# A change to a kernel

A Trainium2 kernel in raw Bass. Each change is traced through the code before it is run; then its result is given, and at the end why.

## The inputs

From the reference program:

~~~python
D_MODEL = 2048
BATCH = 1
SEQ = 256
DEPTH = 1
S5_WIDTH = D_MODEL // 2
S5_GROUP = 16
S5_GROUPS = S5_WIDTH // S5_GROUP
S5_STATE = 64
S5_DT_MIN = 0.001
S5_DT_MAX = 0.1
DN_HEADS = 8
DN_DK = 128
DN_DV = 128
DN_QK_WIDTH = DN_HEADS * DN_DK
DN_V_WIDTH = DN_HEADS * DN_DV
DN_CONV = 4
DN_CHUNK = 64
DN_DT_MIN = 0.001
DN_DT_MAX = 0.1
FFN_DIM = 5632
FFN_CONV = 3
NORM_EPS = 1e-6
OFF_U = S5_WIDTH
OFF_QKV = OFF_U + 2 * DN_QK_WIDTH + DN_V_WIDTH
OFF_Z = OFF_QKV + DN_V_WIDTH
OFF_BETA = OFF_Z + DN_HEADS
OFF_ALPHA = OFF_BETA + DN_HEADS
OFF_GS = OFF_ALPHA + D_MODEL
N_IN = OFF_GS + D_MODEL
SPLITS = [OFF_U, OFF_QKV, OFF_Z, OFF_BETA, OFF_ALPHA, OFF_GS]
GRID_W = 64
CTX_LEN = 256
D_MIX = D_MODEL
D_ATTN = D_MIX // 2
D_RWKV = D_MIX - D_ATTN
HEAD_DIM = 64
N_HEADS_A = D_ATTN // HEAD_DIM
N_KV_HEADS = 4
GQA_GROUP = N_HEADS_A // N_KV_HEADS
WINDOW = 128
BLOCK = 128
BAND = BLOCK + 2 * WINDOW
ROPE_BASE = 10000.0
RWKV_HEAD = 64
N_HEADS_R = D_RWKV // RWKV_HEAD
def setup_inputs(seed=0):
    out = dict(first_inputs(seed))
    for name, value in second_inputs(seed + 1).items():
        if name != "x":
            out[name + "_2"] = value
    return out
def setup_inputs(seed=0):
    import zlib
    import numpy as np
    out = dict(_drawn_inputs(seed))
    spreads = {}
    factors = {'mix_norm_w': 4.271,
     's5_log_dt': 38.352,
     's5_a_re': 64.0,
     's5_a_im': 38.128,
     's5_b_re': 52.584,
     's5_b_im': 54.912,
     's5_c_re': 53.32,
     's5_c_im': 53.736,
     'dn_norm_w': 8.0,
     'ffn_norm_w': 3.855,
     'final_norm_w': 2.742,
     'ada_b_2': 2.781,
     'norm1_g_2': 5.249,
     'norm2_g_2': 26.113,
     'attn_sink_2': 8.0,
     'w_up_2': 13.557,
     'k_k_2': 200.0,
     'k_a_2': 5.173,
     'lnx_g_2': 172.43,
     'lnx_b_2': 200.0,
     'w0_2': 3.664}
    for name, (base, spread) in spreads.items():
        noise = np.random.default_rng([zlib.crc32(name.encode()), seed]).standard_normal(out[name].shape)
        drawn = base * np.exp(spread * noise) if base else spread * noise
        out[name] = jnp.asarray(drawn.astype(out[name].dtype))
    for name, factor in factors.items():
        out[name] = (out[name] * factor).astype(out[name].dtype)
    return out
~~~

## The kernel

This version passes the check below. Parts that the changes do not touch are left out, as marked.

~~~python
import concourse.bass as bass
from concourse import mybir
from contextlib import ExitStack, contextmanager
import numpy as np
F32 = mybir.dt.float32
F32R = mybir.dt.float32r
U32 = mybir.dt.uint32
ALU = mybir.AluOpType
ACT = mybir.ActivationFunctionType
AX = mybir.AxisListType
ds = bass.ds
P = 128
# ... lines 13 to 30 left out
class Steps:
    def __init__(self, sem, names):
        self.sem, self.names, self.k = sem, names, 0
    def did(self, name):
        assert self.names[self.k % len(self.names)] == name, (self.names[self.k % len(self.names)], name)
        self.k += 1
        return self.sem
    def at(self, i, name):
        return self.sem, i * len(self.names) + (self.names.index(name) + 1)
    def before(self, i, bodies=1):
        return self.sem, i * (bodies * len(self.names))
# ... lines 42 to 60 left out
COL, _c0 = {}, 0
for _n, _c in PARAMS:
    COL[_n] = _c0
    _c0 += _c
NPAR = _c0
def program(nc, d):
    ctx = ExitStack()
    with ctx:
        base = (nc.sbuf_base + 63) // 64 * 64
        def sb(name, shape, offset, dt=F32):
            return nc.alloc_sbuf_tensor_at(name, [P] + list(shape), dt, offset=base + int(offset * KB))
        def sem(name):
            return ctx.enter_context(nc.semaphore(name))
        def steps(name, names):
            return Steps(sem(name), names.split())
# ... lines 76 to 79 left out
        par = sb("par", [NPAR], 80)
# ... lines 81 to 91 left out
        H0, A0, TMP = 87.75, 119.75, 191.75
# ... lines 93 to 95 left out
        def pcol(name, n=0, width=1):
            return par[:, COL[name] + n:COL[name] + n + width]
# ... lines 98 to 158 left out
        pa = [ctx.enter_context(nc.psum_tensor(f"pa{n}", [P, 512], F32)) for n in range(4)]
# ... lines 160 to 230 left out
        def norm_act(act, n, x=x):
            for q in range(4):
                act.activation(hf[:, 4 * q:4 * q + 4, :], x[:, 4 * q:4 * q + 4, :], ACT.Square)\
                   .then_inc(na.did(f"sq{q}"), 1)
            act.wait_ge(*nv.at(n, "var"))
            act.activation(rstd[:], var[:], ACT.Sqrt).then_inc(na.did("sqrt"), 1)
        def norm_pe(pe, n):
            for q in range(4):
                pe.wait_ge(*na.at(n, f"sq{q}"))
                for t in range(4 * q, 4 * q + 4):
                    mm = pe.matmul(pa[0][:, 0:T], ones[:], hf[:, t, :], start=t == 0, stop=t == KD - 1)
            mm.then_inc(np_.did("sum"), 1)
        def norm_dve(dve, n, w, out, x=x):
            dve.wait_ge(*np_.at(n, "sum"))
            dve.tensor_scalar(var[:], pa[0][:, 0:T], 1.0 / D, EPS, ALU.mult, ALU.add)\
               .then_inc(nv.did("var"), 1)
            dve.wait_ge(*na.at(n, "sqrt"))
            dve.reciprocal(rstd[:], rstd[:]).then_inc(nv.did("rec"), 1)
            dve.wait_ge(*nv.at(n, "rec"))
# ... lines 250 to 279 left out
        def settle(eng):
            eng.sem_inc(settled, 1)
# ... lines 282 to 314 left out
        mrg_v, mrg_a, mrg_lo = steps("mrg_v", "sum"), sem("mrg_hi"), sem("mrg_lo")
# ... lines 316 to 369 left out
        def s5_coef_act(act):
            act.activation(s_w[:, 0, :], pcol("log_dt", 0, 32), ACT.Exp).then_inc(s5ca.did("dt"), 1)
# ... lines 372 to 375 left out
            act.activation(s_w[:, 7, :], s_w[:, 3, :], ACT.Sin, scale=0.5).then_inc(s5ca.did("half"), 1)
# ... lines 377 to 408 left out
        def s5_pool(pool):
            with pool.Fori(0, 8) as i:
                pool.wait_ge(*s5p.before(i))
                settle(pool)
                pool.dma_start(s_bt[:], d["s5_b"][ds(i, 1)].rearrange("a p r n -> p (a r) n")).then_inc(s5_in, 16)
                pool.wait_ge(*s5v.before(i))
                settle(pool)
                pool.dma_start(s_ct[:], d["s5_c"][ds(i, 1)].rearrange("a p q r n -> p (a q) r n")).then_inc(s5_ct_in, 16)
        def s5_act(act):
            with act.Fori(0, 8) as i:
                act.wait_ge(*s5v.before(i))
                act.wait_ge(*s5p.before(i))
                settle(act)
                act.activation(s_u[:], u[:, ds(i, 1), :], ACT.Copy).then_inc(s5a.did("u"), 1)
                for q in range(4):
                    b = q % 2
                    act.wait_ge(*s5v.at(i, f"f2_{q}"))
                    act.wait_ge(*(s5v.at(i, f"x1_{q - 2}") if q >= 2 else s5v.before(i)))
# ... lines 427 to 430 left out
                    act.wait_ge(*(s5a.at(i, f"cos_{q - 1}") if q else s5a.before(i)))
                    act.activation(s_hs[:], s_fr[:, b, :], ACT.Sin, scale=PI_IN).then_inc(s5a.did(f"hs_{q}"), 1)
# ... lines 433 to 443 left out
        def s5_dve(dve):
            def turns(i, q):
                th = s_w[:, 5, ds(i * 4 + q, 1)]
                dve.wait_ge(*(s5v.at(i, f"f2_{q - 1}") if q else s5v.before(i)))
# ... lines 448 to 451 left out
                dve.wait_ge(*(s5a.at(i, f"hs_{q - 2}") if q >= 2 else s5a.before(i)))
                dve.scalar_tensor_tensor(s_fr[:, q % 2, :], s_io[:], th, s_rd[:], ALU.mult, ALU.subtract)\
                   .then_inc(s5v.did(f"f2_{q}"), 1)
            with dve.Fori(0, 8) as i:
                turns(i, 0)
                dve.wait_ge(s5_ct_in, i * 16 + 16)
                for q in range(4):
# ... lines 459 to 466 left out
                    dve.wait_ge(*s5p.before(i))
# ... lines 468 to 489 left out
                    dve.wait_ge(*(s5p.at(i, f"y_{q - 2}") if q >= 2 else s5p.before(i)))
# ... lines 491 to 496 left out
                dve.wait_ge(*s5a.before(i))
                dve.scalar_tensor_tensor(s_y[:], s_u[:], par[:, ds(i + COL["s5_d"], 1)], pa[2][:, 0:T],
                                         ALU.mult, ALU.add).then_inc(s5v.did("y"), 1)
        def s5_pe(pe):
            def readout(i, q):
                pe.wait_ge(*s5v.at(i, f"x2_{q}"))
                if q == 0:
                    pe.wait_ge(*s5v.before(i))
# ... lines 505 to 507 left out
            with pe.Fori(0, 8) as i:
                pe.wait_ge(*s5a.at(i, "u"))
                pe.wait_ge(s5_in, i * 16 + 16)
                for q in range(4):
                    r = slice(32 * q, 32 * q + 32)
                    pe.wait_ge(*(s5v.at(i, f"v1_{q - 2}") if q >= 2 else s5v.before(i)))
# ... lines 514 to 524 left out
        def unit_act(act, n, base_t):
            with act.Fori(0, 4) as i:
                act.wait_ge(*l2v.before(i + 4 * n))
                settle(act)
                act.activation(d_sq[:], qkv[:, ds(i * 2 + base_t, 2), :], ACT.Square).then_inc(l2a.did("sq"), 1)
                act.wait_ge(*l2v.at(i + 4 * n, "eps"))
                act.activation(d_rn[:], d_rn[:], ACT.Sqrt).then_inc(l2a.did("sqrt"), 1)
                if n == 0:
                    ada_act(act, i + 16, 0)
        def unit_pe(pe, n):
            with pe.Fori(0, 4) as i:
                pe.wait_ge(*l2a.at(i + 4 * n, "sq"))
                pe.wait_ge(*l2v.before(i + 4 * n))
                pe.matmul(pa[0][:], ones[:], d_sq[:], start=True, stop=True).then_inc(l2p.did("sum"), 1)
# ... lines 539 to 542 left out
        def unit_dve(dve, n, base_t, scale):
            with dve.Fori(0, 4) as i:
                j = i + 4 * n
                dve.wait_ge(*l2p.at(j, "sum"))
                dve.tensor_scalar(d_rn[:], pa[0][:].rearrange("p (a t) -> p a t", a=2), EPS, scale,
                                  ALU.add, ALU.mult).then_inc(l2v.did("eps"), 1)
                dve.wait_ge(*l2a.at(j, "sqrt"))
                dve.reciprocal(d_rn[:], d_rn[:]).then_inc(l2v.did("rec"), 1)
                dve.wait_ge(*l2v.at(j, "rec"))
# ... lines 552 to 554 left out
        def rows_act(act):
# ... lines 556 to 560 left out
            act.activation(d_el[H8, 0, 0:1], pcol("a_log")[H8], ACT.Exp).then_inc(rwa.did("ea"), 1)
# ... lines 562 to 649 left out
        def dn_act(act):
            with act.Fori(0, 4) as i:
                act.wait_ge(*dnv.before(i))
# ... lines 653 to 658 left out
                act.wait_ge(*dnp.at(i, "vt"))
                settle(act)
                for a in range(2):
                    for t in range(2):
                        m = a * 2 + t
                        last = act.activation(d_bv[:, m, :], pa[3][:, m * P:m * P + P], ACT.Copy,
                                              scale=d_cols[:, t, 1, ds(i * 2 + a, 1)])
# ... lines 666 to 672 left out
                act.activation(d_qg[:], pa[2][:].rearrange("p (a t) -> p a t", a=2), ACT.Square)\
                   .then_inc(dna.did("sq"), 1)
                act.wait_ge(*dnv.at(i, "var"))
                act.activation(d_kg[:], d_kg[:], ACT.Sqrt).then_inc(dna.did("sqrt"), 1)
                ada_act(act, i + ADA_DN, 1)
        def dn_dve(dve):
            def b2(n):
                return pa[n][:].rearrange("p (a t) -> p a t", a=2)
            with dve.Fori(0, 4) as i:
                dve.wait_ge(*dnv.before(i))
# ... lines 683 to 710 left out
                dve.wait_ge(*dnp.at(i, "kk"))
                dve.tensor_tensor(i_a[:], b4(0), i_a[:], ALU.mult).then_inc(dnv.did("at"), 1)
                dve.tensor_tensor(d_at[:], d_e1[:], bc4(masks[:, 7:8, :]), ALU.mult).then_inc(dnv.did("aqm"), 1)
                dve.wait_ge(*dnv.at(i, "aqm"))
                dve.wait_ge(*dnp.at(i, "kq"))
                dve.tensor_tensor(d_at[:], b4(2), d_at[:], ALU.mult).then_inc(dnv.did("aq"), 1)
                dve.memset(d_s[:], 0.0).then_inc(dnv.did("init"), 1)
                dve.wait_ge(*dnv.at(i, "init"))
# ... lines 719 to 732 left out
                dve.wait_ge(*dnp.at(i, "sum"))
                dve.tensor_scalar(d_kg[:], b2(0), 1.0 / P, EPS, ALU.mult, ALU.add).then_inc(dnv.did("var"), 1)
                dve.wait_ge(*dna.at(i, "sqrt"))
                dve.reciprocal(d_kg[:], d_kg[:]).then_inc(dnv.did("rec"), 1)
                dve.wait_ge(*dnv.at(i, "rec"))
                dve.scalar_tensor_tensor(d_kb[:], b2(2), pcol("dn_norm"), d_kg[:], ALU.mult, ALU.mult)\
# ... lines 739 to 742 left out
        def dn_pe(pe):
# ... lines 744 to 748 left out
            with pe.Fori(0, 4) as i:
# ... lines 750 to 757 left out
                each(lambda a, t, m, s: pe.matmul(pa[0][:, m], d_k[:, a, s], d_kb[:, a, s], start=True, stop=True), "kk")
                pe.wait_ge(*dna.at(i, "q"))
                each(lambda a, t, m, s: pe.matmul(pa[2][:, m], d_k[:, a, s], d_q[:, a, s], start=True, stop=True), "kq")
                pe.wait_ge(*dnv.at(i, "kd"))
                each(lambda a, t, m, s: pe.transpose(pa[3][:, m], d_v[:, a, s], ident[:]), "vt")
                pe.wait_ge(*dnv.at(i, "init"))
                settle(pe)
# ... lines 765 to 768 left out
                for c in range(NCH):
# ... lines 770 to 777 left out
                    settle(pe)
# ... lines 779 to 790 left out
                    ada_chunk_dn(pe, i, c)
                pe.wait_ge(*dna.at(i, "sq"))
                pe.matmul(pa[0][:], ones[:], d_qg[:], start=True, stop=True).then_inc(dnp.did("sum"), 1)
                ada_columns(pe, i + ADA_DN)
        xc = sb("xc", [KD, T], A0 + 32)
# ... lines 796 to 803 stand in the diff
        zr = sb("zr", [8, T], A0)
        q = sb("q", [8, T], A0 + 8)
        ts0 = sb("ts0", [28], A0 + 78)
        t_cos = sb("t_cos", [T], H0)
        t_sin = sb("t_sin", [T], H0 + 1)
# ... lines 809 to 811 left out
        t_s = sb("t_s", [4, T2], H0 + 4.5)
        t_v = sb("t_v", [4, T], H0 + 12.5)
        t_band = sb("t_band", [2, T2], H0 + 16.5)
# ... lines 815 to 819 left out
        k_s, k_a = pair("k_s", [T2], H0, 2), pair("k_a", [T2], H0 + 4, 2)
        k_kd = sb("k_kd", [T2], H0 + 8)
        k_cs = sb("k_cs", [T2], H0 + 10)
        k_gi = sb("k_gi", [T2], H0 + 12)
        k_gp = sb("k_gp", [T2], H0 + 14)
        j_a, j_t = pair("j_a", [4, P], H0, 2), pair("j_t", [4, P], H0 + 4, 2)
        j_tt, j_p = pair("j_tt", [4, P], H0 + 8, 2), pair("j_p", [4, P], H0 + 12, 2)
        k_kk = sb("k_kk", [T2], H0 + 16)
        k_vt = sb("k_vt", [4, P], H0 + 18)
        k_g, k_bh, k_kh = (pair(n, [T2], H0 + o, 2) for n, o in (("k_g", 20), ("k_bh", 24), ("k_kh", 28)))
        R2, R3, R4, RAW = A0 + 16, A0 + 68, A0 + 78.25, 32
        k_ah = pair("k_ah", [T2], R2, 2)
# ... lines 832 to 836 left out
        k_x = sb("k_x", [T], R2 + 13)
        k_bo = sb("k_bo", [T], R2 + 14)
        k_ln = sb("k_ln", [T], R2 + 15)
        k_masks = sb("k_masks", [10, P], R3)
        k_bd = sb("k_bd", [P], R3 + 5)
# ... lines 842 to 847 stand in the diff
        o_lo = sb("o_lo", [KD, T], H0 + 16, F32R)
        def order(e):
            return range(NCH) if e == 0 else range(NCH - 1, -1, -1)
        xc_in = sem("xc_in")
        mix_set = sem("mix_set")
        att_in, rwk_in = sem("att_in"), sem("rwk_in")
        k_up_in, k_gate_in = sem("k_up_in"), sem("k_gate_in")
        rop = steps("rope_pe", "rot")
        rov = steps("rope_dve", "sin cos add")
        vtp, vta = sem("att_v_pe"), sem("att_v_act")
        ata = steps("att_act", "q p0 p1 p2 p3 e t0 t1 t2 t3 o")
        atv = steps("att_dve", "s0 s1 s2 s3 m0 m1 m2 m3 c n d den r g0 g1 g2 g3")
        atp = steps("att_pe", "s0 s1 s2 s3 t0 t1 t2 t3 o")
        low_a = sem("low_act")
# ... lines 862 to 887 stand in the diff
        def mix_scales(dve, link, row, scale, g):
            link(dve.scalar_tensor_tensor(nscale[:, row, :], scale, 1.0, pcol(g, 0, KD), ALU.add, ALU.mult))
        def project2(pe):
            def piece(rnd, k, o, half, wide, turn):
                tiles = [(s, half * 8 + s) for s in range(8)]
# ... lines 893 to 897 left out
                for n, (s, t) in enumerate(tiles):
                    hi, lo = (w[:, k % 4, s * P:s * P + P] for w in (w_hi, w_lo))
                    for w, ctx_in, lat_in, last in ((lo, hc_hi, h_hi, False), (hi, hc_lo, h_lo, False),
# ... lines 901 to 905 left out
                        mm = pe.matmul(po[o % 4][:, T:T2], w, lat_in[:, t, :], start=False, stop=end,
# ... lines 907 to 916 left out
        def shifted(dve, out, src, n, wide, at, inc):
# ... lines 918 to 925 left out
            dve.scalar_tensor_tensor(out[P0 + a], src[P0 + b], par[:, ds_of(COL["ts_prev"], n)], out[P0 + a],
                                     ALU.mult, ALU.add).then_inc(shift_sum, 1)
            dve.wait_ge(shift_sum, at + 2)
            dve.scalar_tensor_tensor(out[P0 + b], src[P0 + a], par[:, ds_of(COL["ts_next"], n)], out[P0 + b],
# ... lines 930 to 933 left out
        def rope_pe(pe, n0, tile, count):
            for j in range(count):
                pe.wait_ge(*rov.before(n0 + j))
# ... lines 937 to 958 left out
        def att_pe(pe, g):
            with pe.Fori(0, 4) as i:
                b = i + 4 * g
                pe.wait_ge(*ata.at(b, "q"))
                pe.wait_ge(*atv.before(b))
# ... lines 964 to 982 left out
        def att_act(act, g):
            with act.Fori(0, 4) as i:
                b = i + 4 * g
                act.wait_ge(*ata.before(b))
# ... lines 987 to 1000 left out
        def att_dve(dve, g):
            with dve.Fori(0, 4) as i:
# ... lines 1003 to 1005 left out
                dve.wait_ge(*ata.before(b))
# ... lines 1007 to 1020 left out
                dve.reciprocal(st[2], st[2]).then_inc(atv.did("r"), 1)
# ... lines 1022 to 1025 left out
        def ffn_up_act(act, phase, f, round_act):
            def body(i, rnd, k):
# ... lines 1028 to 1035 left out
                if k % 4 == 3:
                    act.wait_ge(ff_prod, j + (KF * f + 1))
                    settle(act)
                    act.activation(f_hi[:, ds(j, 1), :], conv_v[:], ACT.Copy).then_inc(ff_hi, 1)
            round_act(act, phase, 22, body)
        def ffn_up_dve(dve, phase, f, round_dve, conv):
            def body(i, rnd, k):
                o, j = k // 2, i * 2 + k // 4
                w = lambda n: par[:, ds(i * 4 + (COL["ffn_conv"] + 88 * n + o), 1)]
# ... lines 1045 to 1097 left out
        def rk_pool(pool):
# ... lines 1099 to 1103 left out
            with pool.Fori(1, 8) as j:
                pool.wait_ge(*rkp.at(j - 1, "a1"))
                settle(pool)
                load(j, 0, k_up_in)
                pool.wait_ge(*rkp.before(j))
                settle(pool)
                load(j, 2, k_gate_in)
        def rk_act(act):
            with act.Fori(0, 8) as j:
# ... lines 1113 to 1120 stand in the diff
                    then(act.activation(k_s[e][:], bank[e][0][:], ACT.Sigmoid, bias=par[:, ds(j + (COL["w0"] + 8 * e), 1)]),
                         f"s{e}")
                    act.wait_ge(*rkp.at(j, f"a{e}"))
                    settle(act)
                    then(act.activation(k_a[e][:], bank[e][1][:], ACT.Sigmoid, bias=par[:, ds(j + (COL["a0"] + 8 * e), 1)]),
                         f"a{e}")
                act.wait_ge(*rkp.at(j, "vt"))
                then(act.activation(k_vt[:], b4(3), ACT.Copy), "vt")
                for e in range(2):
                    act.wait_ge(*rkv.at(j, f"sm{e}"))
                    then(act.activation(k_g[e][:], k_cs[:], ACT.Exp, scale=-DECAY), f"g{e}")
                    then(act.activation(k_gi[:], k_cs[:], ACT.Exp, scale=DECAY), f"gi{e}")
                    then(act.activation(k_gp[:], k_gp[:], ACT.Exp, scale=-DECAY), f"gp{e}")
                    act.wait_ge(*rkp.at(j, f"bt{e}"))
                    then(act.activation(k_bt[e][:], quarters(bank[e][2]), ACT.Copy), f"bt{e}")
                    act.wait_ge(*rkp.at(j, f"kt{e}"))
                    then(act.activation(k_kt[e][:], quarters(bank[e][3]), ACT.Copy), f"kt{e}")
                for x in "cl":
                    for e in range(2):
                        act.wait_ge(*rkp.at(j, f"nv{e}{x}"))
                        act.activation(k_nv[e][:], bank[e][1][:, 0:T].rearrange("p (n c) -> p n c", n=2), ACT.Copy)\
                           .then_inc(rka.did(f"nv{e}{x}"), 1)
                    for s in range(NCH):
                        for e in range(2):
                            c = order(e)[s]
# ... lines 1146 to 1157 stand in the diff
                    ins.then_inc(rkv.did(name), 1)
                    dve.wait_ge(*rkv.at(j, name))
                def signal(ins, name):
                    ins.then_inc(rkv.did(name), 1)
                def scale(name, e=0):
                    return par[:, ds(j + (COL[name] + 8 * e), 1)]
                def tile(v, lat=False):
# ... lines 1165 to 1178 stand in the diff
                        dve.wait_ge(*rka.at(j, "gi0"))
                    s, b = (k_s[e][:], k_cs[:]) if e == 0 else (k_s[e][:, ::-1], k_cs[:, ::-1])
                    then(dve.tensor_tensor_scan(b, k_rst[:], s, 0.0, ALU.mult, ALU.add), f"cs{e}")
                    signal(dve.tensor_tensor(k_gp[:], k_cs[:], k_s[e][:], ALU.subtract), f"sm{e}")
                    dve.wait_ge(*rka.at(j, f"a{e}"))
                    then(dve.tensor_scalar(k_kd[:], k_a[e][:], 1.0, scale("k_a"), ALU.subtract, ALU.mult), f"t{e}")
                    then(dve.scalar_tensor_tensor(k_kd[:], k_kd[:], 1.0, tile(zk), ALU.add, ALU.mult), f"kd{e}")
                    then(dve.tensor_tensor(k_bh[e][:], k_kk[:], k_a[e][:], ALU.mult), f"b0{e}")
                    dve.wait_ge(*rka.at(j, f"gp{e}"))
                    signal(dve.tensor_tensor(k_bh[e][:], k_bh[e][:], k_gi[:], ALU.mult), f"b1{e}")
                    signal(dve.tensor_tensor(k_kh[e][:], k_kd[:], k_gi[:], ALU.mult), f"kh{e}")
                    signal(dve.tensor_tensor(k_ah[e][:], k_kk[:], k_gp[:], ALU.mult), f"ah{e}")
                    bo = k_bo if e == 0 else k_x
                    then(dve.scalar_tensor_tensor(bo[:], k_kd[:, T:T2], scale("r_k"), tile(zr), ALU.mult, ALU.mult), f"bo{e}")
                then(dve.tensor_tensor(k_bo[:], k_bo[:], k_x[:], ALU.add), "bo2")
                for x in "cl":
                    for e in range(2):
                        m = 6 + 2 * e
                        dve.wait_ge(*rkp.at(j, f"im{e}{x}"))
                        signal(dve.tensor_tensor(j_a[e][:], quarters(bank[e][0]), bc4(k_masks[:, 6:7, :]), ALU.mult),
                               f"im{e}{x}")
                        dve.wait_ge(*rkp.at(j, f"nt{e}{x}"))
                        signal(dve.tensor_tensor(k_nt[e][:], quarters(bank[e][1]), bc4(k_masks[:, m:m + 1, :]), ALU.mult),
                               f"nt{e}{x}")
                        if x == "l":
                            m = bc4(k_masks[:, m + 1:m + 2, :])
                            dve.wait_ge(*rkp.at(j, f"ab{e}{x}"))
                            signal(dve.tensor_tensor(k_ab[e][:], quarters(bank[e][2]), m, ALU.mult), f"ab{e}{x}")
                            dve.wait_ge(*rkp.at(j, f"ak{e}{x}"))
                            signal(dve.tensor_tensor(k_ak[e][:], quarters(bank[e][3]), m, ALU.mult), f"ak{e}{x}")
                    if x == "c":
                        dve.memset(k_S[0][:], 0.0)
# ... lines 1211 to 1216 stand in the diff
                            c = order(e)[s]
                            r, n = half(c % 2), c // 2
                            dve.wait_ge(*rkp.at(j, f"ks{e}{x}{c}"))
                            dve.wait_ge(*rka.at(j, f"nv{e}{x}"))
                            signal(dve.tensor_tensor(k_ur[e][r], k_nv[e][r, n, :], bank[e][0][r, 0:P], ALU.subtract),
                                   f"ur{e}{x}{c}")
                        for e in range(2):
                            c = order(e)[s]
                            end = off(x) + c * C + (C - 1 if e == 0 else 0)
                            g = k_g[e][:, end:end + 1]
                            dve.wait_ge(*rkp.at(j, f"st{e}{x}{c}"))
                            then(dve.scalar_tensor_tensor(k_st[e][:], bank[e][3][:, 0:P], g, k_bd[:], ALU.mult, ALU.mult),
                                 f"sa{e}{x}{c}")
# ... lines 1230 to 1235 stand in the diff
                then(dve.tensor_tensor(k_y[:], po[2][:, 0:T], k_y[:], ALU.add), "y1")
                dve.wait_ge(*rkp.at(j, "mean"))
                then(dve.scalar_tensor_tensor(k_y[:], pa[0][:, 0:T], -1.0 / 64, k_y[:], ALU.mult, ALU.add), "yc")
                dve.wait_ge(*rkp.at(j, "var"))
                then(dve.tensor_scalar(k_ln[:], pa[0][:, 0:T], 1.0 / 64, 64e-5, ALU.mult, ALU.add), "eps2")
                dve.wait_ge(*rka.at(j, "sqrt2"))
                then(dve.reciprocal(k_ln[:], k_ln[:]), "rec2")
                then(dve.tensor_tensor(k_y[:], k_y[:], k_ln[:], ALU.mult), "n1")
                then(dve.tensor_scalar(k_y[:], k_y[:], scale("lnx_g"), scale("lnx_b"), ALU.mult, ALU.add), "n2")
                dve.wait_ge(*rkp.at(j, "bonus"))
                then(dve.tensor_tensor(k_x[:], pa[2][:, 0:T], tile(zv, True), ALU.mult), "bv")
                then(dve.tensor_tensor(k_y[:], k_y[:], k_x[:], ALU.add), "add")
                then(dve.tensor_tensor(tile(zr), pa[1][:, 0:T], k_y[:], ALU.mult), "out")
# ... lines 1249 to 1256 stand in the diff
                          .then_inc(rkp.did("sa"[n] + str(e)), 1)
                pe.wait_ge(*rkv.at(j, "vs"))
                for n in range(4):
                    mm = pe.transpose(pa[3][:, n * P:n * P + P], k_bh[1][:, n * P:n * P + P], ident[:])
                mm.then_inc(rkp.did("vt"), 1)
                for e in range(2):
                    pe.wait_ge(*rkv.at(j, f"b1{e}"))
                    for n in range(4):
                        mm = pe.transpose(bank[e][2][:, n * P:n * P + P], k_bh[e][:, n * P:n * P + P], ident[:])
                    mm.then_inc(rkp.did(f"bt{e}"), 1)
                    pe.wait_ge(*rkv.at(j, f"kh{e}"))
                    if e == 0:
                        pe.wait_ge(*rka.at(j, "vt"))
                    for n in range(4):
                        mm = pe.transpose(bank[e][3][:, n * P:n * P + P], k_kh[e][:, n * P:n * P + P], ident[:])
                    mm.then_inc(rkp.did(f"kt{e}"), 1)
                pe.wait_ge(*rkv.at(j, "bo1"))
                pe.wait_ge(*rka.at(j, "kt1"))
                for x in "cl":
                    if x == "l":
                        pe.wait_ge(*rkv.at(j, "rh1"))
                    for a in range(2):
                        for e in range(2):
# ... lines 1280 to 1283 left out
                            if a:
                                pe.wait_ge(*rkp.at(j, f"head{e}{x}"))
                            for out, (name, w, m) in zip(bank[e], products_of):
# ... lines 1287 to 1292 left out
                                if a:
                                    mm.then_inc(rkp.did(f"{name}{e}{x}"), 1)
                            if a == 0:
                                mm.then_inc(rkp.did(f"head{e}{x}"), 1)
                    for e in range(2):
                        pe.wait_ge(*rkv.at(j, f"nt{e}{x}"))
                        for a in range(2):
                            for n in range(2):
                                o = n * P + 64 * a
                                mm = pe.matmul(bank[e][1][:, o:o + 64], k_nt[e][:, 2 * a + n, :],
# ... lines 1303 to 1309 stand in the diff
                    settle(pe)
                    n_inv = j * 2 + (x == "l")
                    invert_pe(pe, n_inv, jinv)
                    for s in range(NCH):
                        for e in range(2):
# ... lines 1315 to 1318 left out
                            else:
                                pe.wait_ge(*rkv.at(j, f"sb{e}{x}{order(e)[s - 1]}"))
                            pe.matmul(bank[e][0][r, 0:P], k_ah[e][:, off(x) + c * C:off(x) + c * C + C], k_S[e][:],
                                      start=True, stop=True).then_inc(rkp.did(f"ks{e}{x}{c}"), 1)
                        for e in range(2):
# ... lines 1324 to 1326 left out
                            pe.wait_ge(*rkv.at(j, f"ur{e}{x}{c}"))
                            settle(pe)
# ... lines 1329 to 1331 left out
                            mm.then_inc(rkp.did(f"u{e}{x}{c}"), 1)
                        for e in range(2):
# ... lines 1334 to 1336 left out
                            pe.wait_ge(*rka.at(j, f"u{e}{x}{c}"))
                            if x == "l":
# ... lines 1339 to 1346 left out
                                mm.then_inc(rkp.did(f"y{e}{x}{c}"), 1)
                            pe.matmul(bank[e][3][:, 0:P], k_bt[e][r, blk, :], k_u[e][r], start=True, stop=False)
                            pe.matmul(bank[e][3][:, 0:P], k_kt[e][r, blk, :], k_vt[r, blk, :], start=False, stop=True)\
                              .then_inc(rkp.did(f"st{e}{x}{c}"), 1)
                pe.wait_ge(*rkv.at(j, "y1"))
                pe.matmul(pa[0][:, 0:T], k_bd[:], k_y[:], start=True, stop=True).then_inc(rkp.did("mean"), 1)
                pe.wait_ge(k_gate_in, j * 16 + 16)
                pe.matmul(pa[1][:, 0:T], k_w[:, 2, :], zg[:, 0, :], start=True, stop=False)
                pe.matmul(pa[1][:, 0:T], k_w[0:32, 3, :], zg[0:32, 1, :], start=False, stop=True)\
                  .then_inc(rkp.did("gate"), 1)
                pe.matmul(pa[2][:, 0:T], k_bd[:], k_bo[:], start=True, stop=True).then_inc(rkp.did("bonus"), 1)
                pe.wait_ge(*rka.at(j, "sq2"))
                pe.matmul(pa[0][:, 0:T], k_bd[:], k_ln[:], start=True, stop=True).then_inc(rkp.did("var"), 1)
        def after_rwkv(sp):
            sp.wait_ge(*rkp.before(8))
            sp.wait_ge(*rka.before(8))
            sp.wait_ge(*rkv.before(8))
# ... lines 1364 to 1371 left out
        def block2_pool(pool):
# ... lines 1373 to 1377 left out
            pool.wait_ge(*ata.before(8))
            pool.wait_ge(*atp.before(8))
            for t, n in ((k_masks, "masks"), (k_bd, "k_bd"), (k_rst, "k_rst")):
                pool.dma_start(t[:], d[n]).then_inc(rwk_in, 16)
            rk_pool(pool)
        def block2_act(act, round_act):
# ... lines 1384 to 1390 left out
            def on_kv(i, rnd, k):
                if k % 2:
                    act.wait_ge(used, rnd * 8 + k + 1)
                    settle(act)
                    act.activation(kv[:, ds(k // 2, 1), :], po[k // 2][:], ACT.Copy).then_inc(free[k // 2], 1)
            def on_q(i, rnd, k):
                if k % 2:
                    act.wait_ge(used, rnd * 8 + k + 1)
                    settle(act)
# ... lines 1400 to 1405 left out
            round_act(act, "w_in2", 2, on_q, 8)
            act.wait_ge(*rov.before(10))
            att_v_act(act)
            att_act(act, 0)
            att_act(act, 1)
# ... lines 1411 to 1416 stand in the diff
                for m in range(2):
                    s = slice(8 * n + 4 * m, 8 * n + 4 * m + 4)
                    act.activation(o_hi[:, s, :], src[:, 4 * m:4 * m + 4, :], ACT.Copy).then_inc(sa.did(f"hi{2 * n + m}"), 1)
            round_act(act, "w_out2", 4, nothing)
            all_freed(act, "ffn_up2")
# ... lines 1422 to 1427 left out
        def block2_dve(dve, round_dve, conv):
# ... lines 1429 to 1439 left out
            link(dve.tensor_tensor(ts0[:], pcol("ts_prev", 0, 28), pcol("ts_next", 0, 28), ALU.add))
            link(dve.tensor_scalar(ts0[:], ts0[:], -1.0, 1.0, ALU.mult, ALU.add))
            def shift_round(dst, n0, base_n, at0, wide=True):
                def body(i, rnd, k):
                    if k % 2:
                        o = k // 2
                        dve.wait_ge(used, rnd * 8 + k + 1)
                        w = T2 if wide else T
# ... lines 1448 to 1451 left out
            def low_round(i, rnd, k):
                if k % 2:
# ... lines 1454 to 1457 left out
                    shifted(dve, out, po[o][:, 0:T2 if o < 2 else T], slice(n, n + 1), o < 2, i * 8 + (32 + 2 * o), free[o])
            nothing = lambda i, rnd, k: None
            round_dve(dve, "w_in2", 2, shift_round(zk, 0, 0, 0))
            round_dve(dve, "w_in2", 2, shift_round(zv, 0, 8, 16), 2)
# ... lines 1462 to 1466 left out
            all_freed(dve, "w_out2")
            rope_dve(dve, 0, lambda j: kv[:, j, T:T2], 2)
            rope_dve(dve, 2, lambda j: q[:, j, :], 8)
            dve.wait_ge(vta, 2)
# ... lines 1471 to 1476 stand in the diff
                    s = slice(8 * n + 4 * m, 8 * n + 4 * m + 4)
                    dve.wait_ge(*sa.at(4, f"hi{2 * n + m}"))
                    dve.tensor_tensor(o_lo[:, s, :], src[:, 4 * m:4 * m + 4, :], o_hi[:, s, :].bitcast(F32), ALU.subtract)\
                       .then_inc(sv.did(f"lo{2 * n + m}"), 1)
# ... lines 1481 to 1494 left out
            norm_dve(dve, 6, lambda t: pcol("final2", t), x)
        def block2_pe(pe):
# ... lines 1497 to 1503 left out
            rope_pe(pe, 0, lambda j: kv[:, j, T:T2], 2)
            rope_pe(pe, 2, lambda j: q[:, j, :], 8)
            att_v_pe(pe)
            pe.wait_ge(vta, 2)
            att_pe(pe, 0)
# ... lines 1509 to 1514 stand in the diff
            project(pe, "ffn_up2", 22, h_hi, h_lo, 16, split=5)
            pe.wait_ge(ff_lo, 2 * KF)
            project_down(pe, "ffn_down2")
            norm_pe(pe, 6)
# ... lines 1519 to 1543 left out
        def _(sp):
            sp.dma_start(cv[:], d["c"]).then_inc(cv_in, 16)
            sp.dma_start(par[:], d["params"]).then_inc(par_in, 16)
# ... lines 1547 to 1565 left out
        def _(act):
# ... lines 1567 to 1620 left out
            act.wait_ge(*s5v.before(8))
            act.wait_ge(*s5p.before(8))
# ... lines 1623 to 1626 left out
            act.wait_ge(*dnv.before(4))
# ... lines 1628 to 1630 left out
            def on_glu(i, rnd, k):
                if k % 2:
                    act.wait_ge(used, rnd * 8 + k + 1)
                    act.wait_ge(*glu_v.before(i * 4 + k // 2))
                    act.activation(sg[:, 0, :], evacuate(k % 4), ACT.Sigmoid).then_inc(free[k % 4], 1)
            round_act(act, "glu", 4, on_glu)
            def on_merge(i, rnd, k):
                act.wait_ge(*mrg_v.at(i * 8 + k, "sum"))
# ... lines 1639 to 1652 left out
        def _(dve):
# ... lines 1654 to 1671 left out
            def conv(dve, out, bank, w, taps, at):
                src = po[bank]
                ins = dve.tensor_scalar(out, src[:, 0:T], w(taps - 1), None, ALU.mult)
                for n, j in enumerate(range(taps - 2, -1, -1)):
# ... lines 1676 to 1678 left out
                    ins = dve.scalar_tensor_tensor(out[:, s:T], src[:, 0:T - s], w(j), out[:, s:T],
# ... lines 1680 to 1719 left out
            def on_merge(i, rnd, k):
                n = i * 8 + k
                dve.wait_ge(used, rnd * 8 + k + 1)
                dve.wait_ge(*mrg_v.before(n))
# ... lines 1724 to 1727 left out
                dve.tensor_tensor(g, g, sg[:, 1, :], ALU.add).then_inc(mrg_v.did("sum"), 1)
# ... lines 1729 to 1747 left out
        def _(pe):
# ... lines 1749 to 1761 left out
            pe.wait_ge(*s5v.before(8))
            unit_pe(pe, 0)
            unit_pe(pe, 1)
            pe.wait_ge(*l2v.before(8))
# ... lines 1766 to 1787 left out
def constants():
# ... lines 1789 to 1794 left out
    before = same & (t[:, None] < t[None, :])
# ... lines 1796 to 1923 left out
~~~

## The check

Each version is built for the chip and then run in the instruction-level simulator with its race detector on. The run must end, and the outputs must be finite and agree with the reference within bounds. A version can fail by a data race, a semaphore race, a deadlock, NaN or inf, wrong values, a read of memory that it has not written, or a refusal by the build. The simulator fills memory that was never written with NaN and refuses most reads of bytes that still belong to an earlier tile.

## Change 1, to the kernel above

~~~diff
--- before.py
+++ after.py
@@ -796,8 +796,8 @@
         hc_hi = sb("hc_hi", [KD, T], A0, F32R)
         hc_lo = sb("hc_lo", [KD, T], A0 + 16, F32R)
         T2 = 2 * T
-        zk = sb("zk", [8, T2], A0 + 32)
-        zv = sb("zv", [8, T2], A0 + 48)
+        zkv = sb("zkv", [16, T2], A0 + 32)
+        zk, zv = zkv[:, 0:8, :], zkv[:, 8:16, :]
         zl = sb("zl", [2, T2], A0 + 64)
         kv = sb("kv", [4, T2], A0 + 68)
         zg = sb("zg", [2, T], A0 + 76)
@@ -842,6 +842,7 @@
         k_w = sb("k_w", [4, P], R3 + 5.5)
         k_rst = sb("k_rst", [T2], R4)
         k_nt = pair("k_nt", [4, P], R4 + 2.75, 2)
+        k_nrm = sb("k_nrm", [T2], R4 + 6.75)
         k_bt, k_kt, k_ab, k_ak = (pair(n, [4, P], RAW + o, 2)
                                   for n, o in (("k_bt", 0), ("k_kt", 4), ("k_ab", 8), ("k_ak", 12)))
         o_hi = sb("o_hi", [KD, T], H0, F32R)
@@ -862,26 +863,27 @@
         def turns_of(x, names):
             return " ".join(n.format(e=e, x=x, c=order(e)[s]) for s in range(NCH) for group in names
                             for e in range(2) for n in group)
-        rka = steps("rk_a", "sqrt s0 a0 s1 a1 vt "
+        rka = steps("rk_a", "s0 a0 s1 a1 vt "
                     + " ".join(f"g{e} gi{e} gp{e} bt{e} kt{e}" for e in range(2)) + " "
-                    + " ".join(f"nv0{x} nv1{x} " + turns_of(x, [["u{e}{x}{c}"]]) for x in "cl")
+                    + " ".join(f"nv0{x} nv1{x} " + turns_of(x, [["u{e}{x}{c}"]]) + (" sqrt" if x == "c" else "") for x in "cl")
                     + " y0 sq2 sqrt2")
-        rkv = steps("rk_v", "kq sq vs eps rec kk "
+        rkv = steps("rk_v", "vs "
                     + " ".join(f"cs{e} sm{e} t{e} kd{e} b0{e} b1{e} kh{e} ah{e} bo{e}" for e in range(2))
                     + " bo2 "
                     + " ".join((" ".join(f"im{e}{x} nt{e}{x}" + (f" ab{e}{x} ak{e}{x}" if x == "l" else "")
-                                         for e in range(2))) + (" init " if x == "c" else " ")
+                                         for e in range(2))) + (" init kq sq eps " if x == "c" else " ")
                                + turns_of(x, [["ur{e}{x}{c}"], ["sa{e}{x}{c}", "sb{e}{x}{c}"]])
-                               + (" rh0 rh1" if x == "c" else "") for x in "cl")
+                               + (" rec kk rh0 rh1" if x == "c" else "") for x in "cl")
                     + " y1 yc eps2 rec2 n1 n2 bv add out")
-        rkp = steps("rk_p", "sum s0 a0 s1 a1 vt bt0 kt0 bt1 kt1 "
+        rkp = steps("rk_p", "s0 a0 s1 a1 vt bt0 kt0 bt1 kt1 "
                     + " ".join(f"head0{x} head1{x} "
                                + " ".join(f"im{e}{x} nt{e}{x}" + (f" ab{e}{x} ak{e}{x}" if x == "l" else "")
-                                          for e in range(2)) + f" nv0{x} nv1{x} "
+                                          for e in range(2)) + f" nv0{x} nv1{x} " + ("sum " if x == "c" else "")
                                + turns_of(x, [["ks{e}{x}{c}"], ["u{e}{x}{c}"],
                                               (["y{e}{x}{c}"] if x == "l" else []) + ["st{e}{x}{c}"]])
                                for x in "cl")
                     + " mean gate bonus var")
+        k0a, k0v, k0p = steps("k0_act", "sqrt"), steps("k0_dve", "kq sq eps rec kk"), steps("k0_pe", "sum")
         bank = (pa, po)
         jinv = [(sem(f"jinv_pe{e}"), sem(f"jinv_dve{e}"), (j_a[e][:], j_t[e][:], j_tt[e][:], j_p[e][:]), bank[e],
                  "tt" if e == 0 else "t") for e in range(2)]
@@ -1113,8 +1115,6 @@
                 def then(ins, name):
                     ins.then_inc(rka.did(name), 1)
                     act.wait_ge(*rka.at(j, name))
-                act.wait_ge(*rkv.at(j, "eps"))
-                then(act.activation(k_gi[:], k_gi[:], ACT.Sqrt), "sqrt")
                 for e in range(2):
                     act.wait_ge(*rkp.at(j, f"s{e}"))
                     settle(act)
@@ -1146,12 +1146,26 @@
                             r = half(c % 2)
                             act.wait_ge(*rkp.at(j, f"u{e}{x}{c}"))
                             act.activation(k_u[e][r], bank[e][1][r, 0:P], ACT.Copy).then_inc(rka.did(f"u{e}{x}{c}"), 1)
+                    if x == "c":
+                        act.wait_ge(*rkv.at(j, "eps"))
+                        act.activation(k_nrm[:], k_nrm[:], ACT.Sqrt).then_inc(rka.did("sqrt"), 1)
                 act.wait_ge(*rkp.at(j, f"y0l{NCH - 1}"))
                 then(act.activation(k_y[:], pa[2][:, 0:T], ACT.Copy), "y0")
                 act.wait_ge(*rkv.at(j, "yc"))
                 then(act.activation(k_ln[:], k_y[:], ACT.Square), "sq2")
                 act.wait_ge(*rkv.at(j, "eps2"))
                 then(act.activation(k_ln[:], k_ln[:], ACT.Sqrt), "sqrt2")
+        def first_keys_dve(dve):
+            dve.tensor_scalar(k_kk[:], zk[:, 0, :], pcol("k_k"), None, ALU.mult).then_inc(k0v.did("kq"), 1)
+            dve.wait_ge(*k0v.at(0, "kq"))
+            dve.tensor_tensor(k_nrm[:], k_kk[:], k_kk[:], ALU.mult).then_inc(k0v.did("sq"), 1)
+            dve.wait_ge(*k0p.at(0, "sum"))
+            dve.tensor_scalar(k_nrm[:], pa[2][:], 1e-12, None, ALU.max).then_inc(k0v.did("eps"), 1)
+            dve.wait_ge(*k0a.at(0, "sqrt"))
+            dve.reciprocal(k_nrm[:], k_nrm[:]).then_inc(k0v.did("rec"), 1)
+            dve.wait_ge(*k0v.at(0, "rec"))
+            dve.tensor_tensor(k_kk[:], k_kk[:], k_nrm[:], ALU.mult).then_inc(k0v.did("kk"), 1)
+            dve.wait_ge(*k0v.at(0, "kk"))
         def rk_dve(dve):
             with dve.Fori(0, 8) as j:
                 def then(ins, name):
@@ -1165,14 +1179,7 @@
                     w = v[:, ds(j, 1), T:T2] if lat else v[:, ds(j, 1), :]
                     return w.rearrange("p a t -> p (a t)")
                 dve.wait_ge(*rkp.before(j))
-                then(dve.tensor_scalar(k_kk[:], tile(zk), scale("k_k"), None, ALU.mult), "kq")
-                signal(dve.tensor_tensor(k_gi[:], k_kk[:], k_kk[:], ALU.mult), "sq")
                 signal(dve.tensor_copy(k_bh[1][:], tile(zv)), "vs")
-                dve.wait_ge(*rkp.at(j, "sum"))
-                then(dve.tensor_scalar(k_gi[:], pa[2][:], 1e-12, None, ALU.max), "eps")
-                dve.wait_ge(*rka.at(j, "sqrt"))
-                then(dve.reciprocal(k_gi[:], k_gi[:]), "rec")
-                then(dve.tensor_tensor(k_kk[:], k_kk[:], k_gi[:], ALU.mult), "kk")
                 for e in range(2):
                     dve.wait_ge(*rka.at(j, f"s{e}"))
                     if e:
@@ -1211,6 +1218,13 @@
                         dve.memset(k_S[1][:], 0.0).then_inc(rkv.did("init"), 1)
                         dve.wait_ge(*rkv.at(j, "init"))
                         settle(dve)
+                        then(dve.tensor_scalar(k_kk[:], zkv[:, ds(j + 1, 1), :].rearrange("p a t -> p (a t)"), par[:, ds(j + (COL["k_k"] + 1), 1)], None, ALU.mult),
+                             "kq")
+                        signal(dve.tensor_tensor(k_nrm[:], k_kk[:], k_kk[:], ALU.mult), "sq")
+                        dve.wait_ge(*rkp.at(j, "sum"))
+                        dve.tensor_scalar(k_nrm[:], pa[2][:], 1e-12, None, ALU.max).then_inc(rkv.did("eps"), 1)
+                        dve.wait_ge(*rkv.at(j, "eps"))
+                        settle(dve)
                     invert_dve(dve, j * 2 + (x == "l"), jinv, k_masks)
                     for s in range(NCH):
                         for e in range(2):
@@ -1230,6 +1244,9 @@
                             signal(dve.scalar_tensor_tensor(k_S[e][:], k_S[e][:], g, k_st[e][:], ALU.mult, ALU.add),
                                    f"sb{e}{x}{c}")
                     if x == "c":
+                        dve.wait_ge(*rka.at(j, "sqrt"))
+                        then(dve.reciprocal(k_nrm[:], k_nrm[:]), "rec")
+                        signal(dve.tensor_tensor(k_kk[:], k_kk[:], k_nrm[:], ALU.mult), "kk")
                         for e in range(2):
                             signal(dve.tensor_tensor(k_rh[e][:], tile(zr), k_g[e][:, T:T2], ALU.mult), f"rh{e}")
                 dve.wait_ge(*rka.at(j, "y0"))
@@ -1249,8 +1266,8 @@
         def rk_pe(pe):
             with pe.Fori(0, 8) as j:
                 pe.wait_ge(k_up_in, j * 16 + 16)
-                pe.wait_ge(*rkv.at(j, "sq"))
-                pe.matmul(pa[2][:], k_bd[:], k_gi[:], start=True, stop=True).then_inc(rkp.did("sum"), 1)
+                pe.wait_ge(*rkv.before(j))
+                settle(pe)
                 for e in range(2):
                     for n in range(2):
                         pe.matmul(bank[e][n][:], k_w[half(e), n, :], zl[half(e), n, :], start=True, stop=True)\
@@ -1303,7 +1320,10 @@
                                                k_vt[:, n + (2 if x == "l" else 0), half(a)], start=True, stop=True)
                         mm.then_inc(rkp.did(f"nv{e}{x}"), 1)
                     if x == "c":
-                        pe.wait_ge(*rkv.at(j, "init"))
+                        pe.wait_ge(*rkv.at(j, "sq"))
+                        pe.matmul(pa[2][:], k_bd[:], k_nrm[:], start=True, stop=True).then_inc(rkp.did("sum"), 1)
+                    if x == "c":
+                        pe.wait_ge(*rkv.at(j, "eps"))
                     else:
                         pe.wait_ge(*rkv.at(j, "ak1l"))
                     pe.wait_ge(*rka.at(j, f"nv1{x}"))
@@ -1411,6 +1431,8 @@
             act.activation(zl[:, 0, :], zl[:, 0, :], ACT.Tanh).then_inc(low_a, 1)
             act.activation(zg[:, 0, :], zg[:, 0, :], ACT.Sigmoid).then_inc(low_a, 1)
             act.activation(zg[:, 1, :], zg[:, 1, :], ACT.Sigmoid).then_inc(low_a, 1)
+            act.wait_ge(*k0v.at(0, "eps"))
+            act.activation(k_nrm[:], k_nrm[:], ACT.Sqrt).then_inc(k0a.did("sqrt"), 1)
             rk_act(act)
             act.wait_ge(*rkv.before(8))
             for n, src in enumerate((q, zr)):
@@ -1471,6 +1493,7 @@
             att_dve(dve, 0)
             att_dve(dve, 1)
             dve.wait_ge(rwk_in, 48)
+            first_keys_dve(dve)
             rk_dve(dve)
             for n, src in enumerate((q, zr)):
                 for m in range(2):
@@ -1509,6 +1532,9 @@
             att_pe(pe, 1)
             pe.wait_ge(low_a, 3)
             pe.wait_ge(rwk_in, 48)
+            pe.wait_ge(*k0v.at(0, "sq"))
+            pe.matmul(pa[2][:], k_bd[:], k_nrm[:], start=True, stop=True).then_inc(k0p.did("sum"), 1)
+            pe.wait_ge(*k0v.at(0, "eps"))
             rk_pe(pe)
             project(pe, "w_out2", 4, o_hi, o_lo, 16, split=4)
             norm_pe(pe, 5)
~~~

### Trace

1. Hunks in order.
- `zk`, `zv` become slices of one `zkv` [16, T2] at A0+32.
- A new `k_nrm` [T2] sits at R4+6.75.
- The name lists of `rka`, `rkv` and `rkp` move `sqrt`, `kq sq eps`, `rec kk` and `sum` into the "c" part; three new semaphores `k0a`, `k0v`, `k0p` appear.
- ACT loses the head `sqrt` and its wait on `eps`, and gains a `sqrt` after the "c" turns.
- `first_keys_dve` is new and fills `k_kk` for trip 0.
- DVE loses the head norm chain; `kq sq eps` follow `init`, and `rec kk` follow the "c" turns.
- PE loses the head matmul into `pa[2]`, waits on `rkv.before(j)`, and gains a `pa[2]` matmul after `nv1c`.
- The three block2 bodies gain the first-key steps.

2. Space and overlap. T2 is 512, so `zk` was 8*512*4 = 16 KiB; `zkv` takes 32 KiB from A0+32 to A0+64, exactly the two old ranges, and `zl` starts at A0+64. `k_nt` is two 2 KiB tiles from R4+2.75 to R4+6.75. `k_nrm` therefore takes R4+6.75 to R4+8.75, which is 119.75+78.25+8.75 = 206.75 KiB above `base`, or 211,712 bytes. The Trainium skill's SBUF page puts usable space near 208 KiB, or 212,992 bytes, leaving about 1,200 bytes. The value of `nc.sbuf_base` is not printed, nor is every earlier owner of those bytes, so neither yields a finding.

3. Do the step names match the emission order? `rkv` in trip j emits `vs`, then both e groups, `bo2`, the `im`/`nt` names, `init`, `kq`, `sq`, `eps`, the "c" turns, `rec`, `kk`, `rh0`, `rh1`. The list reads `init kq sq eps`, turns, `rec kk rh0 rh1`. `rka` emits `nv0c nv1c`, all u names, then `sqrt`, as listed. `rkp` emits `nv0c nv1c`, `sum`, then the turns, as listed. The assertion in `did` holds, and each semaphore is still incremented by one engine.

4. First trip. DVE passes `rwk_in` 48, which Pool issues only after `ata.before(8)` and `atp.before(8)`. So attention is finished on ACT and PE before `k_kk` at H0+16 is overwritten over `t_band`. `kq` is waited to 1, and `sq` writes `k_nrm` for the first time. PE waits `k0v` at 2, multiplies `k_bd` (loaded under `rwk_in`) into `pa[2]`, and raises `k0p`. DVE reads `pa[2]` and overwrites `k_nrm`, raising `k0v` to 3. ACT takes the root, DVE the reciprocal and product, with waits at `rec` and `kk`. Every read of `k_nrm` follows a write.

5. Can these steps block each other? PE waits `low_a` 3; ACT raises all three before its wait on `k0v` `eps`. DVE needs PE's `sum`, and PE needs DVE's `sq`. The chain runs sq, sum, eps, sqrt, rec, kk with no edge backwards. PE enters `rk_pe` after `eps`.

6. Removed head waits. ACT no longer waits `eps` before writing `k_s`, which shares H0..H0+4 with `j_a`; `k_a` shares `j_t`. Can ACT overwrite `j_a` while it is still in use from trip j-1? ACT first waits `rkp.at(j, "s0")`. That matmul follows PE's `rkv.before(j)`, which needs all DVE steps of j-1 through `out`. At j=0 the threshold is 0, but PE has already waited `k0v` `eps`, later than DVE's attention. PE's own reads of the inverse tiles in j-1 were needed for DVE to reach `out`. The overlap is ordered.

7. The same wait covers PSUM. At the start of trip j PE writes `pa[0]`, `pa[1]`, `po[0]`, `po[1]`; the last DVE reads of `pa[1]` and `pa[2]` are `out` and `bv` of j-1, both below `rkv.before(j)`. The final ACT step `sqrt2` precedes DVE's `rec2`, so it is covered. DVE's `vs` writes `k_bh[1]` after `rkp.before(j)`, and PE reads it after `vs`.

8. `pa[2]` in the middle of the trip. It is `bank[0][2]`, last holding the `bt0` transposes; PE waited `kt1` on ACT, later than ACT's `bt0` copy. In "c" only `im` and `nt` are made, so `ab`, which goes to that bank, is absent. PE writes the sum after `sq`, DVE reads it for `eps`, and PE then waits `eps` before `invert_pe`. Does any inverse or turn matmul reach the bank early? No: all follow that wait. DVE reads no bank while PE is writing `pa[2]`, because it is held at `sum`. The skill's PSUM page makes a same-bank overlap an error, so this ordering matters.

9. The old wait on `init` disappears from PE. `eps` is a later count on the same `rkv` semaphore, raised after DVE itself waited `init` and `kq`, so `k_S` is cleared before its first use.

10. `k_kk` is rewritten by `kq` in "c". Its readers in trip j are `b0` and `ah`, both DVE; the later waited `bo2`, on the same semaphore, covers them. PE uses `k_ah` and `k_bh`, not `k_kk`. Nothing printed in the loop shares H0+16..H0+18: `j_p` ends at H0+16 and `k_vt` starts at H0+18. The value therefore survives inversion and turns until `kk`.

11. Same-engine read after write. The skill's VectorE page warns that such a read needs a semaphore. `kq` is a `then`; `rec` is a `then` after ACT's `sqrt`. `kk` is only signalled, but the waited `y1` and later steps lie above it in count, so `b0` in the next trip sees it. The `sq` write of `k_nrm` is followed by `sum`, itself behind `sq`.

12. Indices. At j=0 `kq` takes `zkv` tile 1 with column `k_k`+1, the right pair for trip 1; at j=3, tile 4 and column 4. At j=7 it takes tile 8, which is `zv` tile 0, already written, and the column after `k_k`'s eight. Is that out of bounds? `zkv` has 16 tiles, and `k_a` and others are further `par` names; the exact next column is not printed. The product is never used, `max` with 1e-12 keeps the reciprocal finite, and `o_lo` later overwrites H0+16 after DVE's waited `out`.

13. Loop progress. DVE reaches `sq` after `nt1c`, which PE supplies before its nv matmuls. ACT reaches `sqrt` after the last u, with `eps` long raised; DVE waits it after the last `sb`. PE's "l" part waits `rh1`, after `kk`. No cycle appears.

14. No fault remains from the printed lines. The riskiest new accesses are ACT's early write of `k_s` and the mid-trip use of `pa[2]`; `pe.wait_ge(*rkv.before(j))` and the PE wait on `eps` close them. Residual doubt is the unprinted base and owners of the `k_nrm` bytes. The forecast is a pass.

Verdict before the run: it passes the check (chance of passing: 85 in 100).

### Result

The version passed the check.

## Why change 1 passed

A near version read memory that it had not written, or went out of bounds:

~~~text
RuntimeError: Attempt to read data for sbuf tensor zk_next_198 (id: 155) accessed memory that's potentially conflicting with
  - zk_131 (line 71, 
~~~

From that version to this one:

~~~diff
--- before.py
+++ after.py
@@ -797,6 +797,6 @@
         hc_lo = sb("hc_lo", [KD, T], A0 + 16, F32R)
         T2 = 2 * T
-        zk = sb("zk", [8, T2], A0 + 32)
-        zv = sb("zv", [8, T2], A0 + 48)
+        zkv = sb("zkv", [16, T2], A0 + 32)
+        zk, zv = zkv[:, 0:8, :], zkv[:, 8:16, :]
         zl = sb("zl", [2, T2], A0 + 64)
         kv = sb("kv", [4, T2], A0 + 68)
@@ -843,5 +843,4 @@
         k_rst = sb("k_rst", [T2], R4)
         k_nt = pair("k_nt", [4, P], R4 + 2.75, 2)
-        zk_next = sb("zk_next", [8, T2], A0 + 34)
         k_nrm = sb("k_nrm", [T2], R4 + 6.75)
         k_bt, k_kt, k_ab, k_ak = (pair(n, [4, P], RAW + o, 2)
@@ -1220,5 +1219,5 @@
                         dve.wait_ge(*rkv.at(j, "init"))
                         settle(dve)
-                        then(dve.tensor_scalar(k_kk[:], tile(zk_next), par[:, ds(j + (COL["k_k"] + 1), 1)], None, ALU.mult),
+                        then(dve.tensor_scalar(k_kk[:], zkv[:, ds(j + 1, 1), :].rearrange("p a t -> p (a t)"), par[:, ds(j + (COL["k_k"] + 1), 1)], None, ALU.mult),
                              "kq")
                         signal(dve.tensor_tensor(k_nrm[:], k_kk[:], k_kk[:], ALU.mult), "sq")
~~~

The easiest place to break was the read of the next trip's keys. The line `zkv[:, ds(j + 1, 1), :]` takes tiles 1 to 8, one past the eight key tiles on the last trip. It is safe because `zkv = sb("zkv", [16, T2], A0 + 32)` is one tensor and `zk, zv = zkv[:, 0:8, :], zkv[:, 8:16, :]` are views of it. The shifted rounds therefore write the bytes under the tensor that is read, and tile 8 is `zv` tile 0, inside the 16 tiles.

The near version instead declared `zk_next` at A0+34, 16 KiB ending at A0+50, over the last 14 KiB of `zk` and the first 2 KiB of `zv`. The bytes were the wanted ones, but no printed line writes them as `zk_next`. The message refuses that read and names `zk`. The rule comes from the message: bytes belong to the tensor that wrote them.

The moved norm chain is ordered too. PE waits `rkv` `sq` before writing `pa[2]`, and `eps` before `invert_pe`. `pe.wait_ge(*rkv.before(j))` holds back the next trip's head matmuls, and so ACT's write of `k_s`.

On a chip. No chip run of this version is shown, and a pass in the simulator leaves that open.

The trace in hindsight. Step 12 came closest to deciding it: tile 8 is "`zv` tile 0, already written", within 16 tiles. Step 2 recounted A0+32 to A0+64. Neither asked under which tensor those bytes are written, the point on which the near version fell. Steps 6 to 9 close the moved waits with the right lines. The pass settles, for the simulator, step 2's doubt about space and the owners of `k_nrm`, and step 12's about the column after `k_k`. Steps 8 and 10 assumed the left-out `products_of` lines touch neither `pa[2]` in "c" nor `k_kk`; the pass agrees with that but does not print them.

To carry over: when a change reads one buffer's bytes at a shifted index that can run into its neighbour, check that reads and writes go through one declared tensor; most reads through a second tensor laid over bytes that the first one wrote are refused by this simulator.
